# A change to a kernel

A Trainium2 kernel in raw Bass. Each change is traced through the code before it is run; then its result is given, and at the end why.

## The inputs

From the reference program:

~~~python
D_MODEL = 1024
BATCH = 1
SEQ = 512
DEPTH = 2
CTX_LEN = 256
GRID_W = 64
ROPE_BASE = 10000.0
Q_BLOCK = 128
EPS = 1e-6
NEG_INF = -1e30
MLA_HEADS = 8
MLA_Q_RANK = 384
MLA_KV_RANK = 256
MLA_NOPE = 64
MLA_ROPE = 32
MLA_V = 64
SWA_HEADS = 8
SWA_KV_HEADS = 2
SWA_HEAD_DIM = 64
WINDOW = 128
DIFF_HEADS = 8
DIFF_HALF = 64
DIFF_V = 128
N_EXPERTS = 64
N_GROUPS = 8
TOPK_GROUPS = 4
TOP_K = 8
EXPERT_FF = 256
SHARED_FF = 256
ROUTED_SCALE = 2.5
MOE_BLOCK = 128
EVEN_SPLITS = [MLA_Q_RANK, MLA_KV_RANK, MLA_ROPE, SWA_HEADS * SWA_HEAD_DIM,
               SWA_KV_HEADS * SWA_HEAD_DIM, SWA_KV_HEADS * SWA_HEAD_DIM]
EVEN_IN = sum(EVEN_SPLITS)
EVEN_OUT = MLA_HEADS * MLA_V + SWA_HEADS * SWA_HEAD_DIM
ODD_IN = DIFF_HEADS * (4 * DIFF_HALF + DIFF_V)
ODD_OUT = DIFF_HEADS * DIFF_V
N_EVEN = (DEPTH + 1) // 2
N_ODD = DEPTH // 2
kernel_name = 'hybrid_mla_swa_diffattn_moe_dit'
_drawn_inputs = setup_inputs
def setup_inputs(seed: int = 0) -> dict:
    key = jax.random.key(seed)
    ks = iter(jax.random.split(key, 32))
    D = D_MODEL
    def nrm(shape, scale=1.0):
        return jax.random.normal(next(ks), shape, jnp.float32) * scale
    def gain(shape):
        return 1.0 + nrm(shape, 0.02)
    return {
        'x': nrm((BATCH, SEQ, D)),
        'c': nrm((BATCH, D)),
        'ctx': nrm((BATCH, CTX_LEN, D)),
        'c_ctx': nrm((D,)),
        'w_ada': nrm((DEPTH, D, 6 * D), 0.5 * D ** -0.5),
        'b_ada': nrm((DEPTH, 6 * D), 0.02),
        'g_mix': gain((DEPTH, D)),
        'g_ffn': gain((DEPTH, D)),
        'wa_in': nrm((N_EVEN, D, EVEN_IN), D ** -0.5),
        'ga_q': gain((N_EVEN, MLA_Q_RANK)),
        'ga_kv': gain((N_EVEN, MLA_KV_RANK)),
        'wa_uq': nrm((N_EVEN, MLA_Q_RANK, MLA_HEADS * (MLA_NOPE + MLA_ROPE)), MLA_Q_RANK ** -0.5),
        'wa_ukv': nrm((N_EVEN, MLA_KV_RANK, MLA_HEADS * (MLA_NOPE + MLA_V)), MLA_KV_RANK ** -0.5),
        'wa_sink': nrm((N_EVEN, SWA_HEADS)),
        'wa_out': nrm((N_EVEN, EVEN_OUT, D), EVEN_OUT ** -0.5),
        'wc_in': nrm((N_ODD, D, ODD_IN), D ** -0.5),
        'lam_q1': nrm((N_ODD, DIFF_HALF), 0.1),
        'lam_k1': nrm((N_ODD, DIFF_HALF), 0.1),
        'lam_q2': nrm((N_ODD, DIFF_HALF), 0.1),
        'lam_k2': nrm((N_ODD, DIFF_HALF), 0.1),
        'gc_sub': gain((N_ODD, DIFF_V)),
        'wc_out': nrm((N_ODD, ODD_OUT, D), ODD_OUT ** -0.5),
        'w_router': nrm((DEPTH, D, N_EXPERTS), D ** -0.5),
        'b_router': nrm((DEPTH, N_EXPERTS), 0.01),
        'we_gate': nrm((DEPTH, N_EXPERTS, D, EXPERT_FF), D ** -0.5),
        'we_up': nrm((DEPTH, N_EXPERTS, D, EXPERT_FF), D ** -0.5),
        'we_down': nrm((DEPTH, N_EXPERTS, EXPERT_FF, D), EXPERT_FF ** -0.5),
        'ws_gate': nrm((DEPTH, D, SHARED_FF), D ** -0.5),
        'ws_up': nrm((DEPTH, D, SHARED_FF), D ** -0.5),
        'ws_down': nrm((DEPTH, SHARED_FF, D), SHARED_FF ** -0.5),
        'g_final': gain((D,)),
    }
def setup_inputs(seed=0):
    import zlib
    import numpy as np
    out = dict(_drawn_inputs(seed))
    spreads = {}
    factors = {'g_mix': 4.177,
     'ga_q': 8.0,
     'ga_kv': 5.122,
     'wa_sink': 8.0,
     'gc_sub': 4.933,
     'g_final': 2.775}
    for name, (base, spread) in spreads.items():
        noise = np.random.default_rng([zlib.crc32(name.encode()), seed]).standard_normal(out[name].shape)
        drawn = base * np.exp(spread * noise) if base else spread * noise
        out[name] = jnp.asarray(drawn.astype(out[name].dtype))
    for name, factor in factors.items():
        out[name] = (out[name] * factor).astype(out[name].dtype)
    return out
~~~

## The kernel

This version passes the check below. Parts that the changes do not touch are left out, as marked.

~~~python
from contextlib import ExitStack
import numpy as np
import concourse.bass as bass
from concourse import mybir
F32 = mybir.dt.float32
BF16 = mybir.dt.bfloat16
I32 = mybir.dt.int32
U32 = mybir.dt.uint32
F32R = mybir.dt.float32r
ALU = mybir.AluOpType
ACT = mybir.ActivationFunctionType
AX = mybir.AxisListType.X
P = 128
# ... lines 14 to 16 left out
NL, NT = SEQ // P, (SEQ + CTX) // P
# ... lines 18 to 22 left out
SH, SKV, SD = 8, 2, 64
DH, DHALF, DV = 8, 64, 128
DC = 4 * DHALF + DV
LAM_INIT = 0.8 - 0.6 * float(np.exp(-0.3))
EVEN_IN = QR + KVR + ROPE + SH * SD + 2 * SKV * SD
NE, NG, TOPG, TOPK, FF = 64, 8, 4, 8, 256
# ... lines 29 to 36 left out
class Plan:
    def __init__(self, nt, caps):
# ... lines 39 to 59 left out
        left, steps = nt * P * TOPK, sorted([CB * c + 1 for c in caps] + [P] * (nt * TOPK))
# ... lines 61 to 70 left out
C_EPS = C_IOTA + 1
# ... lines 72 to 114 left out
    def __call__(self, ins, sem=None):
# ... lines 116 to 124 left out
        ins = nc.tensor.matmul(acc, xl, wh, start=False, stop=(stop and i == n - 1))
    if sem is not None:
        ins.then_inc(sem, 1)
def build(nc, a, out):
    with ExitStack() as whole:
# ... lines 130 to 135 left out
            held.append(nc.alloc_semaphore(name))
            return held[-1]
        def end_stage():
            nc.clear_and_free_semaphores(held)
            held.clear()
            nc.all_engine_barrier()
        def dram(name, shape, dt=F32):
            return nc.dram_tensor(name, shape, dt, kind="Internal").ap()
        mod_d = dram("mod_d", [2, 2, 6 * D])
        f_d = [dram(f"f_d{l}", [NT * P, D]) for l in range(2)]
        y_d = [dram(f"y_d{l}", [nt * P * TOPK, D]) for l, nt in enumerate((NT, NL))]
# ... lines 147 to 149 left out
        eps = cst[:, C_EPS:C_EPS + 1]
# ... lines 151 to 155 left out
        def mod_rows(l, v, j):
            return mod_d[l, v:v + 1, j * D:(j + 1) * D].to_broadcast([P, D])
# ... lines 158 to 167 left out
        def bc(ap, n):
            return ap.unsqueeze(1).to_broadcast([ap.shape[0], n, ap.shape[1]])
        def bcl(ap, n):
            return ap.unsqueeze(len(ap.shape)).to_broadcast(list(ap.shape) + [n])
        def stage_front(t_, wq0):
# ... lines 173 to 175 left out
            with ExitStack() as ctx:
                craw = sb(ctx, "B_craw", [P, 2, KD])
                cs = sb(ctx, "B_cs", [P, KD, 32])
                bias = sb(ctx, "B_bias", [P, 512])
# ... lines 180 to 222 left out
                for s in range(NT + 1):
# ... lines 224 to 230 left out
                        calls += [(0, s), (1, s), (2, s), (3, s), ("Q0", s), ("Q1", s)]
                    if s >= 1:
                        uses.append(("KM", s - 1))
                use = {u: n for n, u in enumerate(uses)}
                call = {u: n for n, u in enumerate(calls)}
                with nc.Block() as block:
                    @block.sync
                    def _(sp):
                        def rows(t):
                            sp.dma_start(h[:, t % 2], a["x"][0, t * P:(t + 1) * P]).then_inc(s_hin[t % 2], 16)
# ... lines 241 to 248 left out
                        def load_bias(q):
                            for v in range(2):
                                sp.dma_start(bias[v:P:32], a["b_ada"][q // 3, q % 3 * QN:(q % 3 + 1) * QN].rearrange("(g n) -> g n", n=512)).then_inc(s_b, 16)
# ... lines 252 to 286 left out
                    @block.gpsimd
                    def _(pool):
                        nc.gpsimd.memset(cs[:], 0.0).then_inc(s_zero, 1)
                        nc.gpsimd.memset(bias[:], 0.0).then_inc(s_zero, 1)
# ... lines 291 to 304 left out
                    @block.scalar
                    def _(act):
                        link = Chain(act, s_act)
                        def norm(t):
# ... lines 309 to 315 left out
                            nc.scalar.activation(st[:, 0, 1:2], st[:, 0, 0:1], ACT.Sqrt, bias=eps, scale=1.0 / D).then_inc(s_rt, 1)
                        def root_c(t):
                            act.wait_ge(s_ss, 2 * t + 2)
                            nc.scalar.activation(st[:, 1, 1:2], st[:, 1, 0:1], ACT.Sqrt, bias=eps, scale=1.0 / QR)
                            nc.scalar.activation(st[:, 2, 1:2], st[:, 2, 0:1], ACT.Sqrt, bias=eps, scale=1.0 / KVR).then_inc(s_crt, 1)
                        def evac(kind, t):
# ... lines 322 to 324 left out
                            tok = slice(t * P, (t + 1) * P)
                            if kind == "A":
# ... lines 327 to 329 left out
                                for k in range(KD // 2):
                                    ins = nc.scalar.activation(aT[:, k], src[:, k], ACT.Identity, scale=mc[:, v, KD + k:KD + k + 1], bias=mc[:, v, k:k + 1])
                            elif kind == "C":
                                if t == 0:
                                    act.wait_ge(s_g, 32)
                                for k in range(3):
                                    nc.scalar.activation(cT[:, k], src[:, k], ACT.Copy, scale=gq[:, k:k + 1])
                                for k in range(2):
                                    ins = nc.scalar.activation(cT[:, 3 + k], src[:, 3 + k], ACT.Copy, scale=gkv[:, k:k + 1])
                            elif kind == "QS":
                                nc.scalar.activation(qsT[:, :, tok], src[:, 0:4], ACT.Copy, scale=float(SD) ** -0.5)
                                ins = nc.scalar.activation(ksT[:, tok], src[:, 4], ACT.Copy)
                            elif kind == "QM":
                                ins = nc.scalar.activation(qmT[:, :, tok], src[0:MQ], ACT.Copy, scale=float(MQ) ** -0.5)
                            else:
                                ins = nc.scalar.activation(kmT[:, :, tok], src[0:MQ], ACT.Copy)
# ... lines 346 to 368 left out
                    @block.vector
                    def _(dve):
                        link = Chain(dve, s_dve)
                        V = nc.vector
                        def norm(t):
                            dve.wait_ge(s_rt, t + 1)
                            link(V.reciprocal(st[:, 0, 2:3], st[:, 0, 1:2]))
# ... lines 376 to 397 left out
                        def chunk(t, c):
# ... lines 399 to 418 left out
                            elif c == 2:
# ... lines 420 to 422 left out
                                if lat:
                                    heads = src.rearrange("p (h d) -> p h d", d=SD)
# ... lines 425 to 616 left out
        def stage_attend0(t_, o, fT, ahead):
# ... lines 618 to 647 left out
            with ExitStack() as ctx:
# ... lines 649 to 672 left out
                def read_of(Q):
                    return nth[Q - 2] + 1 if Q >= 2 and Q != FIRST and Q != FIRST + 1 else 0
                def place(n, b):
                    first = (n + 1) // 2
                    return (0, b) if b < first else (1, b - first)
                with nc.Block() as block:
                    @block.sync
                    def _(sp):
                        sp.dma_start(sink[:], a["wa_sink"][0:1, :].to_broadcast([P, 8])).then_inc(s_sink, 16)
                        sp.dma_start(h[:, 0:NL], a["x"][0].rearrange("(t p) d -> p t d", p=P)).then_inc(s_h, 16)
                        for k in range(len(ahead)):
                            sp.dma_start(raw_in(fT, k), a["wa_out"][0].rearrange("(k p) n -> p k n", p=P)[:, k]).then_inc(ahead[k], 16)
                        sp.wait_ge(s_h, 16)
                    @block.gpsimd
                    def _(pool):
                        nc.gpsimd.memset(kz[:], 0.0).then_inc(s_z, 1)
                        pool.wait_ge(s_z, 1)
                        for g in range(SKV):
                            own = slice(SD * g, SD * g + SD)
                            nc.gpsimd.tensor_copy(kz[own, g], ksT[own]).then_inc(s_kz, 1)
                    @block.tensor
# ... lines 694 to 755 left out
                    @block.vector
                    def _(dve):
# ... lines 758 to 781 left out
                        def sums(Q):
# ... lines 783 to 792 left out
                            link(V.reciprocal(rcp[:], sl))
                            link(V.tensor_copy(rsum[:, C % 2], bcl(rcp[:], MV)), s_rs)
# ... lines 795 to 815 left out
                    @block.scalar
                    def _(act):
                        for i in range(N + 8):
                            if i < N:
# ... lines 820 to 824 left out
                                nc.scalar.activation(prob[:, i % 3, 0:len(ks) * P], psS[:, i % 2, c0:512 + CTX], ACT.Exp,
                                                     bias=nmax[:, Q, u:u + 1], accum_out=ssum[:, Q, u:u + 1]).then_inc(s_e, 1)
                            if 2 <= i < N + 2:
# ... lines 828 to 835 left out
                                nc.scalar.activation(turned(Q)[:, s, f:n, x * P:(x + 1) * P], psP[:, 1, 0:n - f], ACT.Copy).then_inc(s_eva, 1)
# ... lines 837 to 840 left out
                            for Q in done:
                                if i == end[Q] + 1:
# ... lines 843 to 846 left out
                                    nc.scalar.activation(bsum[:], psO[:, C % 2, 1], ACT.Copy).then_inc(s_bs, 1)
# ... lines 848 to 852 left out
        def stage_out(l, nt, o, fT, lg, sel, su, w_out_in, gain_in, ahead):
            turned = gain_in is None
            oT = o[:].rearrange("p t d -> p (t d)").rearrange("p (c n) -> p c n", c=KD)
            with ExitStack() as ctx:
# ... lines 857 to 892 left out
                for t in range(nt + 1):
                    if t + 1 < nt and not turned:
                        uses.append(("O", t + 1))
                    if t >= 1:
                        uses.append(("F", t - 1))
                use = {u: n for n, u in enumerate(uses)}
                with nc.Block() as block:
                    @block.sync
                    def _(sp):
                        if gain_in is not None:
                            sp.dma_start(gsub[:], gain_in.rearrange("(p o) -> p o", o=1)).then_inc(s_gs, 16)
                        for k in range(len(ahead), KD):
# ... lines 905 to 910 left out
                        sp.dma_start(brt[:], a["b_router"][l:l + 1, :].to_broadcast([P, NE])).then_inc(s_br, 16)
                        sp.dma_start(w_r[:], kview(a["w_router"][l])).then_inc(s_wr, 16)
                        for t in range(nt):
                            if t == nt - 2:
                                sp.wait_ge(s_ol, nt)
                                for i in range(2):
                                    k = slice(i * KD // 2, (i + 1) * KD // 2)
# ... lines 918 to 923 left out
                    @block.scalar
                    def _(act):
# ... lines 926 to 929 left out
                        def evac(kind, t):
                            if kind == "O" and turned:
                                if t >= 2:
                                    act.wait_ge(s_y, t - 1)
                                nc.scalar.activation(oT_hi[:, t % 2], oT[:, :, t * P:(t + 1) * P], ACT.Copy).then_inc(s_oh, 1)
# ... lines 935 to 937 left out
                            if kind == "O":
                                for b in range(2):
                                    sl = slice(4 * b, 4 * b + 4)
                                    ins = nc.scalar.activation(oT_hi[:, t % 2, sl], psT[:, n % 2, sl], ACT.Copy, scale=gsub[:, 0:1])
                            else:
                                ins = nc.scalar.activation(fT[:, :, t * P:(t + 1) * P], psT[:, n % 2], ACT.Copy)
                            ins.then_inc(s_oT, 1)
                        def norm(t):
# ... lines 946 to 951 left out
                            nc.scalar.activation(st[:, 1:2], st[:, 0:1], ACT.Sqrt, bias=eps, scale=1.0 / D).then_inc(s_rt, 1)
# ... lines 953 to 956 left out
                        for k in range(KD):
                            act.wait_ge(s_w[k], 16)
                            nc.scalar.activation(w_hi[:, k], w_raw[k], ACT.Copy).then_inc(s_wh, 1)
                        for t in range(nt + 1):
# ... lines 961 to 966 left out
                            if t == nt - 2:
                                scores(0, nt - 2)
                                nc.scalar.activation(warm[:, 0:1], eps, ACT.Sqrt)
                            if t == nt - 1:
                                nc.scalar.activation(warm[:, 1:2], eps, ACT.Sigmoid)
# ... lines 972 to 974 left out
                        nc.scalar.activation(su[:, 1, 0], psY[:, 0, FF:2 * FF], ACT.Copy)
                    @block.vector
                    def _(dve):
# ... lines 978 to 993 left out
                        def choose(t0, t1, n):
                            c, V = slice(t0, t1), nc.vector
                            g = slice(t0 * NG, t1 * NG)
# ... lines 997 to 1003 left out
                            me = bcl(gs[:, c], NG)
                            other = gs[:, c].unsqueeze(2).to_broadcast([P, t1 - t0, NG, NG])
# ... lines 1006 to 1013 left out
                            link(V.tensor_tensor(big, big, bcl(gm[:, g], NE // NG), ALU.mult))
                            link(V.tensor_scalar(gm[:, g], gm[:, g], -NEG, NEG, ALU.mult, ALU.add))
                            link(V.tensor_tensor(big, big, bcl(gm[:, g], NE // NG), ALU.add))
# ... lines 1017 to 1068 left out
                    def _(pe):
# ... lines 1070 to 1085 left out
                        for t in range(nt + 1):
                            if t + 1 < nt and not turned:
                                turn("O", t + 1)
                            if t < nt:
# ... lines 1090 to 1092 left out
                                for k in range(KD):
                                    if t == 0:
                                        pe.wait_ge(s_wl, k + 1)
                                    for b in range(2):
                                        c, xh = slice(b * 512, (b + 1) * 512), oT_hi[:, t % 2, k]
# ... lines 1098 to 1118 left out
        def load_gate_up(eng, l, slot, e, landed):
            for m, name in enumerate(("we_gate", "we_up")):
                eng.dma_start(slot[0][:, m], a[name][l, bass.ds(e, 1)].rearrange("o (p k) n -> p (o k) n", p=P)).then_inc(landed, 16)
        def load_down(eng, l, slot, e, landed):
            eng.dma_start(slot[1], a["we_down"][l, bass.ds(e, 1)].rearrange("o (p k) n -> p (o k) n", p=P)).then_inc(landed, 16)
        def expert_of(eng, i):
            return eng.value_load(ctl_i[0:1, bass.ds(i, 1)], min_val=0, max_val=NE - 1)
        def stage_moe(l, nt, fT, lg, sel, su, o, raw):
            NB8 = nt * TOPK
# ... lines 1128 to 1132 left out
            with ExitStack() as ctx:
                S = lambda n: sem(f"E{l}_{n}_s")
                T = lambda n, shape, dt=F32: sb(ctx, f"E{l}_{n}", shape, dt)
# ... lines 1136 to 1153 left out
                tmp = T("tmp", [P, max(XB * D, 2 * TOPK * 2 * TBL)])
# ... lines 1155 to 1164 left out
                eq = tmp[:, 0:NB8 * NE].rearrange("p (t k e) -> p t k e", t=nt, k=TOPK)
                pay = tmp[:, 0:2 * TOPK * 2 * TBL].rearrange("p (u k c n) -> p u k c n", u=2, k=TOPK, c=2)
                onep = yb[:].rearrange("p u (k n) -> p u k n", k=TOPK)
# ... lines 1168 to 1170 left out
                oneb = flat[:, 0:TOPK * TBL].rearrange("p (k n) -> p k n", n=TBL)
# ... lines 1172 to 1175 left out
                v8, w8 = (spare[:, i * NB8:(i + 1) * NB8].rearrange("p (t k) -> p t k", k=TOPK) for i in range(2))
# ... lines 1177 to 1213 left out
                e_tx, e_gu, e_ht, e_dn = (S(f"e_{n}") for n in ("tx", "gu", "ht", "dn"))
                e_xa, e_xv, e_sil, e_mul, e_hT, e_y = (S(f"e_{n}") for n in ("xa", "xv", "sil", "mul", "hT", "y"))
                s_raw = S("raw")
                def extras_of(eng):
                    return eng.value_load(ctl_i[0:1, NCTL:NCTL + 1], min_val=1, max_val=plan.extras)
                with nc.Block() as block:
                    @block.sync
                    def _(sp):
                        sp.dma_start(wd, kview(a["ws_down"][l])).then_inc(s_wd_, 16)
                        for c in range(nv):
                            sp.dma_start(yb[:, c], mod_rows(l, c, 5)).then_inc(s_gt, 16)
# ... lines 1225 to 1268 left out
                    @block.gpsimd
                    def _(pool):
                        G = nc.gpsimd
                        def hidden(t):
                            if t >= 1:
                                pool.wait_ge(s_gc, t)
                            G.tensor_tensor(up[:, t % UPS], up[:, t % UPS], sg[:, t % UPS], ALU.mult).then_inc(s_hm, 1)
                        def rows_in(j, index, landed):
                            pool.indirect_dma_start(xb[:, j], None, f_d[l][0:nt * P], bass.IndirectOffsetOnAxis(ap=index.bitcast(U32), axis=0),
                                                    bounds_check=nt * P - 1, oob_is_err=False).then_inc(landed, 16)
                        def rows_out(j, index, landed):
                            pool.indirect_dma_start(y_d[l], bass.IndirectOffsetOnAxis(ap=index.bitcast(U32), axis=0), yb[:, j], None,
                                                    bounds_check=nt * P * TOPK - 1, oob_is_err=False).then_inc(landed, 16)
                        def gather(g):
                            rows_in(g % XB, gat[:, g:g + 1], s_x[g % XB])
                        hidden(0)
                        pool.wait_ge(s_gt, 16 * nv)
                        pool.wait_ge(s_wd_, 16)
                        if nv > 1:
                            G.tensor_tensor(wds[1], wd, bc(yb[:, 1], KF), ALU.mult).then_inc(s_fold, 1)
                            pool.wait_ge(s_fold, 1)
                        G.tensor_tensor(wd, wd, bc(yb[:, 0], KF), ALU.mult).then_inc(s_fold, 1)
# ... lines 1291 to 1293 left out
                        G.tensor_copy(gi[:], gat[:, NGR:NGR + 1]).then_inc(e_gi, 1)
# ... lines 1295 to 1301 left out
                        with pool.Fori(0, m) as x:
                            pool.wait_ge(e_tx, x + 1)
                            G.tensor_copy(gi[:], gat[:, bass.ds(x + (NGR + 1), 1)]).then_inc(e_gi, 1)
# ... lines 1305 to 1308 left out
                            G.tensor_copy(si[:], sca[:, bass.ds(x + NGR, 1)]).then_inc(e_si, 1)
# ... lines 1310 to 1326 left out
                    @block.tensor
                    def _(pe):
# ... lines 1329 to 1345 left out
                        def table(t):
                            pe.wait_ge(s_tab, t + 1)
                            for k in range(TOPK):
                                ins = nc.tensor.matmul(psS[:, 0:2 * TBL].rearrange("p (c n) -> p c n", c=2), onep[:, t % 2, k], pay[:, t % 2, k],
                                                       start=(t == 0 and k == 0), stop=(t == nt - 1 and k == TOPK - 1))
# ... lines 1351 to 1406 left out
                        def landed(g, m):
# ... lines 1408 to 1490 left out
                    def _(act):
                        def copies(t):
# ... lines 1493 to 1496 left out
                            nc.scalar.activation(up[:, t % UPS], psG[:, t % 2, FF:2 * FF], ACT.Copy).then_inc(s_gc, 1)
                        def shared_hidden(t):
# ... lines 1499 to 1501 left out
                            nc.scalar.activation(hT[:, t % 2], psH[:, 0:KF], ACT.Copy).then_inc(s_shT, 1)
                        def rows(done):
                            nc.scalar.activation(xT[:, 0:4], psX[:, 0], ACT.Copy).then_inc(done, 1)
                        def silu(done):
                            nc.scalar.activation(sil[:], psG[:, 0, 0:FF], ACT.Silu).then_inc(done, 1)
                        def hidden(j, done):
                            nc.scalar.activation(hT[:, j], psH[:, 0:KF], ACT.Copy).then_inc(done, 1)
                        def out_rows(j, i, done):
                            nc.scalar.activation(yb[:, j].rearrange("p (b n) -> p b n", b=2), psY[:], ACT.Copy, scale=wgt[:, i]).then_inc(done, 1)
# ... lines 1511 to 1560 left out
                    @block.vector
                    def _(dve):
# ... lines 1563 to 1570 left out
                        link(V.reciprocal(tot[:], tot[:]))
                        link(V.tensor_scalar(tot[:], tot[:], ROUTED, None, ALU.mult))
                        link(V.tensor_tensor(wt[:], wt[:], bcl(tot[:], NE), ALU.mult))
# ... lines 1574 to 1614 left out
                        for t in range(nt):
                            ins = V.tensor_tensor(eq[:, t], v[:, t].unsqueeze(1).to_broadcast([P, 8, NE]), bcl(v8[:, t], NE), ALU.is_equal)
# ... lines 1617 to 1629 left out
                        t8 = tokv[:].rearrange("p (t k) -> p t k", k=TOPK)
                        link(V.tensor_scalar(t8, bcl(tok, TOPK), float(TOPK), -float(nt * P * TOPK), ALU.mult, ALU.add))
                        link(V.tensor_tensor(t8, t8, bc(cst[:, C_COL:C_COL + TOPK], nt), ALU.add))
                        dve.wait_ge(s_fold, nv)
                        for t in range(nt):
                            c = slice(t * TOPK, (t + 1) * TOPK)
                            link(V.tensor_tensor(oneb, bc(cst[:, C_COL:C_COL + TBL], TOPK), bcl(blk[:, c], TBL), ALU.is_equal))
                            if t >= 2:
                                dve.wait_ge(s_tmm, t - 1)
                            V.tensor_tensor(onep[:, t % 2], bc(cst[:, C_COL:C_COL + P], TOPK), bcl(place[:, c], P), ALU.is_equal)
                            V.tensor_tensor(pay[:, t % 2, :, 0], oneb, bcl(tokv[:, c], TBL), ALU.mult)
                            link(V.tensor_tensor(pay[:, t % 2, :, 1], oneb, bcl(w8f[:, c], TBL), ALU.mult), s_tab)
# ... lines 1642 to 1644 left out
                        link(V.tensor_scalar(rowi[:], psS[:, 0:TBL], float(nt * P * TOPK), None, ALU.add))
# ... lines 1646 to 1668 left out
        def stage_last():
            PIECES, ON_PE = TOPK // 2, 2
            with ExitStack() as ctx:
                S = lambda n: sem(f"H_{n}_s")
                T = lambda n, shape, dt=F32: sb(ctx, f"H_{n}", shape, dt)
# ... lines 1674 to 1681 left out
                psA = ps(ctx, "H_psA", [P, 2, 2, 512])
                s_y = [S(f"y{g}") for g in range(PIECES * NL)]
                s_v, s_pe, s_h, s_rt, s_out0, s_acc = S("v"), S("pe"), S("h"), S("rt"), S("o"), S("acc")
                s_out, s_act, s_dve = [S("out0"), S("out1")], S("act"), S("dve")
                rows_of = y_d[1].rearrange("(t p k) d -> t p k d", p=P, k=TOPK)
                with nc.Block() as block:
                    @block.sync
                    def _(sp):
                        for t in range(NL):
                            for n in range(PIECES):
                                sp.dma_start(y[t][:, n], rows_of[t, :, 2 * n:2 * n + 2]).then_inc(s_y[PIECES * t + n], 16)
# ... lines 1693 to 1697 left out
                    @block.tensor
# ... lines 1699 to 1710 left out
                    @block.scalar
                    def _(act):
                        link = Chain(act, s_act)
                        act.dma_start(gate[:], mod_rows(1, 0, 5)).then_inc(s_v, 16)
                        act.dma_start(gain[:], a["g_final"].rearrange("(o d) -> o d", o=1).to_broadcast([P, D])).then_inc(s_v, 16)
                        for t in range(NL):
                            act.wait_ge(s_h, t + 1)
                            link(nc.scalar.activation(junk[:], h[:, t], ACT.Square, accum_out=st[:, t, 0:1]))
                            nc.scalar.activation(st[:, t, 1:2], st[:, t, 0:1], ACT.Sqrt, bias=eps, scale=1.0 / D).then_inc(s_rt, 1)
                    @block.vector
                    def _(dve):
                        link = Chain(dve, s_dve)
                        def normed(t):
                            dve.wait_ge(s_rt, t + 1)
                            link(nc.vector.reciprocal(st[:, t, 2:3], st[:, t, 1:2]))
# ... lines 1726 to 1729 left out
                        for t in range(NL):
# ... lines 1731 to 1736 left out
                            for b in range(2):
                                c = slice(b * 512, (b + 1) * 512)
# ... lines 1739 to 1746 left out
        def stage_mix1(o, raw):
            with ExitStack() as ctx:
                S = lambda n: sem(f"I_{n}_s")
                T = lambda n, shape, dt=F32: sb(ctx, f"I_{n}", shape, dt)
# ... lines 1751 to 1760 left out
                vv01 = raw[:, 4 * NT * P:6 * NT * P].rearrange("p (u s d) -> p u s d", u=2, d=DV)
# ... lines 1762 to 1770 left out
                lamj = T("lamj", [P, DV])
                lam2 = T("lam2", [P, 2])
                nlam = T("nlam", [P, 1])
                ost = T("ost", [P, NL, DH])
# ... lines 1775 to 1777 left out
                vv = [vv01[:, 0], vv01[:, 1], flat[:, 6 * NT * P:7 * NT * P].rearrange("p (s d) -> p s d", d=DV)]
# ... lines 1779 to 1795 left out
                (s_pr, s_prd, s_pra, s_qk, s_tr, s_tre, s_s, s_nm, s_e, s_cb, s_t, s_eva, s_pv, s_oc, s_act, s_dve, s_fin, s_rec) = (
                    S(n) for n in ("pr", "prd", "pra", "qk", "tr", "tre", "s", "nm", "e", "cb", "t", "eva", "pv", "oc", "act", "dve", "fin", "rec"))
                cos = cst[:, C_COS:C_COS + NL * SD].rearrange("p (t d) -> p t d", t=NL)
                sin = cst[:, C_SIN:C_SIN + NL * SD].rearrange("p (t d) -> p t d", t=NL)
                rows_of = y_d[0].rearrange("(t p k) d -> t p k d", p=P, k=TOPK)
                UNITS = DH * NL
                EARLY = 2
                def number(hd, s):
                    return EARLY * s + hd if hd < EARLY else NT * hd + s
                def entry(hd, i):
                    if hd == EARLY:
                        return RAW + i if i < RAW else None
# ... lines 1808 to 1820 left out
                    return psS[:, 1] if n < EARLY * NT and n % 2 else psC[:]
                def of_step(u):
                    later = (DH - EARLY) * NT
                    return [(EARLY + p // NT, p % NT) for p in range(later) if 1 + p * (UNITS - 6) // later == u]
                steps = [(u, of_step(u)) for u in range(UNITS + 1)]
                with nc.Block() as block:
                    @block.sync
                    def _(sp):
                        def weights(hd, pieces=range(WS)):
                            for i in pieces:
                                k = slice(i * KD // WS, (i + 1) * KD // WS)
# ... lines 1832 to 1839 left out
                        def rows(g):
                            if g >= RING:
                                sp.wait_ge(s_yf, g - RING + 1)
                            k = slice(g % 4 * 2, g % 4 * 2 + 2)
# ... lines 1844 to 1846 left out
                        for n, name in enumerate(("lam_q1", "lam_k1", "lam_q2", "lam_k2")):
                            sp.dma_start(lamv[:, n], a[name][0:1, :].to_broadcast([P, DHALF])).then_inc(s_lam, 16)
# ... lines 1849 to 1854 left out
                        for hd in range(EARLY + 1, DH):
                            weights(hd)
                    @block.tensor
                    def _(pe):
# ... lines 1859 to 1866 left out
                        def project(hd, s):
# ... lines 1868 to 1875 left out
                            c, b = slice(s * P, (s + 1) * P), hd % 2
# ... lines 1877 to 1892 left out
                        def scores(u):
# ... lines 1894 to 1903 left out
                            for c in (slice(0, 512), slice(512, 768)):
# ... lines 1905 to 1936 left out
                        for u, fresh in steps:
                            if u < UNITS:
# ... lines 1939 to 1953 left out
                    @block.vector
                    def _(dve):
                        link = Chain(dve, s_dve)
                        V = nc.vector
                        def split_low(hd, i):
                            dve.wait_ge(s_wh, WS * hd + i + 1)
                            k = slice(i * KD // WS, (i + 1) * KD // WS)
# ... lines 1961 to 1981 left out
                        def normed(t):
                            dve.wait_ge(s_rt, t + 1)
                            link(V.reciprocal(st[:, t, 2:3], st[:, t, 1:2]))
# ... lines 1985 to 1987 left out
                        def low(t):
                            dve.wait_ge(s_thi, t + 1)
                            c = slice(t * P, (t + 1) * P)
# ... lines 1991 to 2017 left out
                        def combine(u):
                            dve.wait_ge(s_e, 2 * u + 2)
                            link(V.reciprocal(rs[:, u % 4], ssum[:, u % 2]))
                            link(V.tensor_scalar(cf[:, u % 2:u % 2 + 1], rs[:, u % 4, 1:2], ssum[:, u % 2, 0:1], nlam[:], ALU.mult, ALU.mult))
                            link(V.scalar_tensor_tensor(prob[:, u % 2, 0], prob[:, u % 2, 1], cf[:, u % 2:u % 2 + 1], prob[:, u % 2, 0], ALU.mult, ALU.add), s_cb)
                        def keep(u):
                            hd, t = u // NL, u % NL
                            dve.wait_ge(s_pv, u + 1)
                            V.tensor_scalar(o[:, t, hd * DV:(hd + 1) * DV], psO, rs[:, u % 4, 0:1], None, ALU.mult).then_inc(s_oc, 1)
                        for t in range(NT + 3):
# ... lines 2028 to 2048 left out
                            if t == NT - 1:
                                dve.wait_ge(s_lam, 64)
                                for m in range(2):
                                    link(V.tensor_tensor_reduce(lamj[:, 0:DHALF], lamv[:, 2 * m], lamv[:, 2 * m + 1], 1.0, 0.0, ALU.mult, ALU.add, lam2[:, m:m + 1]))
# ... lines 2053 to 2059 left out
                        for u, fresh in steps:
                            if u < UNITS:
                                maximum(u)
                                combine(u)
                            for x in fresh[:1]:
                                rotate(*x)
                            if u >= 1:
                                keep(u - 1)
                            for x in fresh[1:]:
                                rotate(*x)
                            for hd, s in fresh:
                                if hd + 1 < DH and 1 <= s <= WS:
                                    split_low(hd + 1, s - 1)
                        dve.wait_ge(s_fin, 1)
                        link(V.reciprocal(ost[:], ost[:]), s_rec)
                        for t in range(1, NL):
                            ov = o[:, t].rearrange("p (h d) -> p h d", d=DV)
                            V.tensor_tensor(ov, ov, bcl(ost[:, t], DV), ALU.mult)
                    @block.gpsimd
                    def _(pool):
                        G = nc.gpsimd
                        for v in range(2):
                            pool.dma_start(gate[:, v], mod_rows(0, v, 5)).then_inc(s_m, 16)
                            for j in range(2):
                                pool.dma_start(affine[:, v, j], mod_d[1, v, j * D:(j + 1) * D].rearrange("(p k) -> p k", k=KD)).then_inc(s_af, 16)
                        pool.wait_ge(s_rec, 1)
                        ov = o[:, 0].rearrange("p (h d) -> p h d", d=DV)
                        G.tensor_tensor(ov, ov, bcl(ost[:, 0], DV), ALU.mult)
                    @block.scalar
                    def _(act):
                        link = Chain(act, s_act)
                        def split_high(hd, i):
                            g = entry(hd, i) if hd >= EARLY else 0
# ... lines 2093 to 2098 left out
                            k = slice(i * KD // WS, (i + 1) * KD // WS)
                            nc.scalar.activation(w_hi[:, hd % 2, k], piece_of(hd, i), ACT.Copy).then_inc(s_wh, 1)
                        def squares(t):
                            act.wait_ge(s_h, t + 1)
                            link(nc.scalar.activation(aT_hi[:, :, t * P:(t + 1) * P], h[:, t].rearrange("p (k n) -> p k n", k=KD), ACT.Square, accum_out=st[:, t, 0:1]))
                            nc.scalar.activation(st[:, t, 1:2], st[:, t, 0:1], ACT.Sqrt, bias=eps, scale=1.0 / D).then_inc(s_rt, 1)
                        def high(t):
# ... lines 2106 to 2111 left out
                            for k in range(KD):
                                ins = nc.scalar.activation(tmp[:, k], psT[:, k], ACT.Identity, bias=affine[:, v, 0, k:k + 1], scale=affine[:, v, 1, k:k + 1])
                            link(ins)
                            nc.scalar.activation(aT_hi[:, :, t * P:(t + 1) * P], tmp, ACT.Copy).then_inc(s_thi, 1)
                        def copy_v(hd, s):
# ... lines 2117 to 2121 left out
                            nc.scalar.activation(vv[hd % 3][:, s], product_of(n)[:, 4 * DHALF:DC], ACT.Copy).then_inc(s_pra, 1)
                        def copy_qk(hd, s):
# ... lines 2124 to 2127 left out
                            if s < NL:
                                nc.scalar.activation(qkT[hd % 3][:, 0, s * P:(s + 1) * P], psV[:, 0], ACT.Copy, scale=float(DHALF) ** -0.5)
                            nc.scalar.activation(qkT[hd % 3][:, 1, s * P:(s + 1) * P], psV[:, 1], ACT.Copy).then_inc(s_tre, 1)
                        def exps(u):
                            if u >= 2:
                                act.wait_ge(s_t, u - 1)
                            for m in range(2):
                                act.wait_ge(s_nm, 2 * u + m + 1)
                                nc.scalar.activation(prob[:, u % 2, m], psS[:, m, 0:NT * P], ACT.Exp, bias=nmax[:, u % 2, m:m + 1],
                                                     accum_out=ssum[:, u % 2, m:m + 1]).then_inc(s_e, 1)
                        def evac(u):
# ... lines 2139 to 2141 left out
                            nc.scalar.activation(pT[:, u % 2], psP[:, 0:NT], ACT.Copy).then_inc(s_eva, 1)
                        def length(u):
                            hd, t = u // NL, u % NL
                            act.wait_ge(s_oc, u + 1)
                            return nc.scalar.activation(lamj[:], o[:, t, hd * DV:(hd + 1) * DV], ACT.Square, accum_out=ost[:, t, hd:hd + 1])
                        for i in range(2 * WS):
                            split_high(i // WS, i % WS)
                        for t in range(NT + 3):
                            if 1 <= t < NT + 1:
                                squares(t - 1)
# ... lines 2152 to 2169 left out
                        for u, fresh in steps:
                            if u >= 1:
                                evac(u - 1)
                            if u < UNITS:
# ... lines 2174 to 2176 left out
                                left = None
                            for x in fresh[:1]:
                                copy_v(*x)
                                left = x
                            if 1 <= u < UNITS:
                                length(u - 1)
                            for x in fresh[1:]:
                                copy_v(*x)
                                copy_qk(*left)
                                left = x
                            for hd, s in fresh:
                                if hd + 1 < DH and 1 <= s <= WS:
                                    split_high(hd + 1, s - 1)
                        link(length(UNITS - 1))
                        nc.scalar.activation(ost[:], ost[:], ACT.Sqrt, bias=eps, scale=1.0 / DV).then_inc(s_fin, 1)
        def routing(ctx, l, nt, side):
            return (sb(ctx, f"fT{l}", [P, KD, nt * P], side=side), sb(ctx, f"lg{l}", [P, nt, NE], side=side),
                    sb(ctx, f"sel{l}", [P, nt, NE], side=side))
        with ExitStack() as first:
            wq0 = sb(first, "wq0", [P, KD, 2048])
# ... lines 2197 to 2247 left out
~~~

## The check

Each version is built for the chip and then run in the instruction-level simulator with its race detector on. The run must end, and the outputs must be finite and agree with the reference within bounds. A version can fail by a data race, a semaphore race, a deadlock, NaN or inf, wrong values, a read of memory that it has not written, or a refusal by the build. The simulator fills memory that was never written with NaN and refuses most reads of bytes that still belong to an earlier tile.

## Change 1, to the kernel above

~~~diff
--- before.py
+++ after.py
@@ -1278,7 +1278,7 @@
                                                     bounds_check=nt * P - 1, oob_is_err=False).then_inc(landed, 16)
                         def rows_out(j, index, landed):
                             pool.indirect_dma_start(y_d[l], bass.IndirectOffsetOnAxis(ap=index.bitcast(U32), axis=0), yb[:, j], None,
-                                                    bounds_check=nt * P * TOPK - 1, oob_is_err=False).then_inc(landed, 16)
+                                                    bounds_check=nt * P * TOPK - 1, oob_is_err=False, compute_op=ALU.add).then_inc(landed, 16)
                         def gather(g):
                             rows_in(g % XB, gat[:, g:g + 1], s_x[g % XB])
                         hidden(0)
~~~

### Trace

1. The diff has one hunk. In `rows_out`, the indirect DMA from `yb[:, j]` into `y_d[l]` gains `compute_op=ALU.add`. It touches the DRAM tensors `y_d0` ([6144, 1024] F32) and `y_d1` ([4096, 1024] F32), the source slots `yb[:, j]`, and the index columns. The increments through `landed` keep the value 16. No semaphore, shape or bound changes.

2. Is the operand legal? The call is on `pool`, thus the GpSimd queue with software descriptors. The Trainium skill, on the DMA page, ties accumulate during DMA to exactly that queue, and names an indirect scatter with accumulate-add as an existing form. Source and destination are both F32: `yb` feeds an F32 `y_d` through `dram(..., dt=F32)`; the declaration of `yb` lies in omitted lines, yet it takes `mod_rows` rows by a plain sync DMA, which may not cast, so F32 follows. No refusal is visible on the printed lines.

3. What does the write do now? Before, row r of `y_d[l]` received `yb[p, j]`. Now it receives old(r) + `yb[p, j]`, so each destination row is read first. Question: who gives old(r) a value?

4. `y_d = [dram(f"y_d{l}", [nt * P * TOPK, D]) for l, nt in enumerate((NT, NL))]` makes tensors of kind "Internal". They carry no input data and the declaration names no initial value. Printed uses of `y_d`: `rows_out` as destination; `rows_of = y_d[1].rearrange(...)` in `stage_last` as source; `rows_of = y_d[0].rearrange(...)` in `stage_mix1` as source. No printed line writes zeros there. Omitted lines could hold such a fill, but the former version overwrote each row by a plain scatter, and needs none.

5. Would a row be written twice, such that an accumulate had a purpose? Token slots are numbered by `t8 = tok * TOPK - nt*P*TOPK` plus the column, then `rowi = psS[:, 0:TBL] + nt*P*TOPK`. For l = 0: token 0, k 0 gives 0; token 100, k 3 gives 803; token 767, k 7 gives 6143. Each (token, k) pair has its own row. An empty place in a block has a table sum of 0, so its rowi is 6144, above `bounds_check=nt * P * TOPK - 1` = 6143, and `oob_is_err=False` drops it. For l = 1 the limit is 4096 against 4095. So each row is hit once, and duplicates within one DMA do not arise.

6. Follow the first trip: the first block's scatter on layer 0 reads row r of `y_d0`, which no earlier instruction wrote. The simulator holds NaN in never-written memory. Then NaN + `yb` is NaN and is stored in that row; or the simulator stops at the read itself. A middle block, with other rows, meets the same state, and so does the last one, since the rows are disjoint. Every token has 8 rows, so all of them are affected.

7. Which of the two comes first? The check names both a read of memory that it has not written and NaN as failures. An accumulating destination is read inside the DMA's own write. If the destination read is not tested as an ordinary source read, the sum yields NaN, and the NaN is met at that DMA's result or at its consumer: `stage_mix1` loads `y_d[0]` by `rows_of`, adds into `h`, and squares it in `squares`. From there every token row of the output is NaN.

8. Does the read side bring a race? Consecutive scatters may be in flight together through different `landed` semaphores. The skill's warning on accumulating DMAs concerns other accesses to the same bytes; step 5 makes the rows disjoint by data. A race detector that takes the whole `y_d[l]` as the dynamic footprint would already see overlapping writes between scatters in the former version. Whether it treats an accumulate's read against another scatter's write differently cannot be told from the printed lines; the waits between scatters are in omitted lines. This stays possible, below the certain fault.

9. Could hidden state rescue the values? `y_d0` and `y_d1` are separate tensors, each filled only in its own `stage_moe`, so layer 1 does not inherit finite layer 0 rows. Even a zeroed DRAM would give right sums, since each row is hit once; but the check states NaN fill.

10. Weighing: the read of unwritten `y_d` rows is certain on every schedule, given that no printed line initialises them. The forecast is that NaN, added into every expert output row, is reported; an explicit unwritten-read refusal at the same DMA is the nearest alternative, and a race report comes after that.

Verdict before the run: it produces NaN or inf (chance of passing: 5 in 100).

### Result

The version produced NaN or inf.

~~~text
NonfiniteError: y_d0 has 262144 nan elements, 100%
~~~

## Trying a fix

Steps 4, 6 and 7 hold: `y_d0` has no initial value, and the NaN surfaces at its reader. The 262144 elements are 128 * 2 * 1024, one two-`k` piece of `rows_of` in `stage_mix1`. Both `y_d` tensors need zeros, landed before any scatter.

~~~diff
--- before.py
+++ after.py
@@ -2193,4 +2193,21 @@
             return (sb(ctx, f"fT{l}", [P, KD, nt * P], side=side), sb(ctx, f"lg{l}", [P, nt, NE], side=side),
                     sb(ctx, f"sel{l}", [P, nt, NE], side=side))
+        def stage_zero():
+            own = [nc.alloc_semaphore(name) for name in ("Z_set_s", "Z_out_s")]
+            with ExitStack() as ctx:
+                zero = sb(ctx, "Z_zero", [P, D])
+                with nc.Block() as block:
+                    @block.gpsimd
+                    def _(pool):
+                        nc.gpsimd.memset(zero[:], 0.0).then_inc(own[0], 1)
+                    @block.sync
+                    def _(sp):
+                        sp.wait_ge(own[0], 1)
+                        for y, nt in zip(y_d, (NT, NL)):
+                            sp.dma_start(y.rearrange("(p n) d -> p n d", p=P), bc(zero[:], nt * TOPK)).then_inc(own[1], 16)
+                        sp.wait_ge(own[1], 32)
+            nc.clear_and_free_semaphores(own)
+            nc.all_engine_barrier()
+        stage_zero()
         with ExitStack() as first:
             wq0 = sb(first, "wq0", [P, KD, 2048])
~~~

Each `y_d` row becomes zero before the barrier, so the single add per row yields `yb` exactly, for both layers. The wait for 32 covers both DMAs, each worth 16. `Z_zero` takes 4096 bytes a partition and is released before `wq0`. Risks are the left-out body of `sb`, the barrier placed before the first stage, the broadcast source of the DMA, and a race report on the scatters of layer 1, which the first run likely never reached. Chance of passing: 83 in 100.

The patched version passed the check.

The pass confirms that zeroed rows plus one add give finite, right outputs on both layers; the patched version was not run on a chip. It cures the fault and keeps the accumulate. It orders the fill of both `y_d` tensors before the first stage starts. The pass does not show whether that early barrier is needed. No other printed line uses an accumulating DMA.

## Why change 1 failed

The rule that decides the case is that an accumulating DMA reads its destination before it writes it, so the destination needs a defined value. The Trainium skill's DMA page states it; the NaN fill comes from the check. Before the change, the plain scatter overwrote each row and never used its old contents, so `kind="Internal"` tensors without a fill did no harm.

On a chip the rows would add to whatever HBM held there, so results would depend on leftover bytes: harm, not run.

The trace in hindsight. Steps 3, 4 and 6 decided it, and they hold. Step 6 left open whether the simulator stops at the destination read; the run shows stored NaN, met at the consumer that step 7 names. The row numbers of step 5 recount correctly: 100 × 8 + 3 = 803 and 767 × 8 + 7 = 6143. Step 4 rested partly on left-out lines, where a fill could have stood; the NaN result shows that none reached the rows of the reported piece. Step 8's possible race rested on left-out waits; the patched version keeps the accumulate on both layers and passed with the race detector on, so no race was reported. Step 9's remark that zeroed DRAM would give right sums is what the patched version bears out.

To carry over. When a plain scatter becomes an accumulating one, check that every destination row holds the value from which its sum is to start before its first add, because the accumulate reads the old contents.
